# A change to a kernel

A Trainium2 kernel in raw Bass. Each change is traced through the code before it is run; then its result is given, and at the end why.

## The inputs

From the reference program:

~~~python
D_MODEL = 1024
BATCH = 1
SEQ = 256
DEPTH = 1
N_BRANCH = 4
BRANCH_WIDTH = 512
RWKV_HEADS = 8
RWKV_HEAD_DIM = BRANCH_WIDTH // RWKV_HEADS
RWKV_DECAY_RANK = 64
RWKV_ICL_RANK = 64
RWKV_VALUE_RANK = 32
RWKV_GATE_RANK = 128
RWKV_LNX_EPS = 64e-5
HGRN_HEADS = 4
HGRN_HEAD_DIM = BRANCH_WIDTH // HGRN_HEADS
MLSTM_HEADS = 4
MLSTM_HEAD_DIM = BRANCH_WIDTH // MLSTM_HEADS
CHUNK = 64
LRU_BLOCKS = 8
LRU_BLOCK_DIM = BRANCH_WIDTH // LRU_BLOCKS
LRU_C = 8.0
CONV_WIDTH = 4
N_EXPERTS = 32
TOP_K = 4
D_EXPERT = 1024
SWIGLU_LIMIT = 7.0
SWIGLU_ALPHA = 1.702
EXPERT_BLOCK = 128
D_PLE = 256
LN_EPS = 1e-5
NORM_EPS = 1e-6
DEEPNORM_ALPHA = (2 * DEPTH) ** 0.25
DEEPNORM_BETA = (8 * DEPTH) ** -0.25
RWKV_SPLITS = (BRANCH_WIDTH, BRANCH_WIDTH, BRANCH_WIDTH, RWKV_DECAY_RANK, RWKV_ICL_RANK, RWKV_GATE_RANK)
RWKV_COLS = 3 * BRANCH_WIDTH + RWKV_DECAY_RANK + RWKV_ICL_RANK + RWKV_GATE_RANK
HGRN_COLS = 4 * BRANCH_WIDTH
MLSTM_COLS = 4 * BRANCH_WIDTH + 2 * MLSTM_HEADS
def setup_inputs(seed=0):
    out = dict(first_inputs(seed))
    for name, value in second_inputs(seed + 1).items():
        if name != "x":
            out[name + "_2"] = value
    return out
def setup_inputs(seed=0):
    import zlib
    import numpy as np
    out = dict(_drawn_inputs(seed))
    spreads = {}
    factors = {'rwkv_w2': 4.174,
     'rwkv_a0': 3.367,
     'rwkv_k_k': 3.4,
     'rwkv_k_a': 3.491,
     'rwkv_lnx_g': 4.004,
     'rwkv_lnx_b': 6.003,
     'hgrn_norm_w': 3.9,
     'mlstm_conv_b': 5.312,
     'mlstm_i_bias': 200.0,
     'mlstm_norm_w': 3.444,
     'lru_bx': 22.247,
     'lru_ba': 37.956,
     'router_b': 2.779,
     'expert_b_gu': 8.0,
     'expert_b_down': 6.397,
     'ln2_b': 2.947,
     'norm_g_2': 3.534,
     'b_ada_2': 8.0,
     'pool_scale_2': 2.982}
    for name, (base, spread) in spreads.items():
        noise = np.random.default_rng([zlib.crc32(name.encode()), seed]).standard_normal(out[name].shape)
        drawn = base * np.exp(spread * noise) if base else spread * noise
        out[name] = jnp.asarray(drawn.astype(out[name].dtype))
    for name, factor in factors.items():
        out[name] = (out[name] * factor).astype(out[name].dtype)
    return out
~~~

## The kernel

This version passes the check below. Parts that the changes do not touch are left out, as marked.

~~~python
import numpy as np
import concourse.bass as bass
from concourse import mybir
from contextlib import ExitStack
F32 = mybir.dt.float32
I32 = mybir.dt.int32
ALU = mybir.AluOpType
ACT = mybir.ActivationFunctionType
AX = mybir.AxisListType
P = 128
T = 256
TT = T // P
D = 1024
KD = D // P
W = 512
# ... lines 16 to 21 left out
EXPERTS = 32
CAP = 64
# ... lines 24 to 29 left out
    at = 0
# ... lines 31 to 42 left out
        at, n = CONST[name]
# ... lines 44 to 56 left out
    at = CONST["level64"][0]
# ... lines 58 to 61 left out
def by_units(w, widths):
    rows = w.reshape(KD, P, -1).transpose(1, 0, 2)
# ... lines 64 to 66 left out
    at = C_COL + 4 * W + 8
# ... lines 68 to 87 left out
    at = 0
# ... lines 89 to 159 left out
def small_no(name):
    return SMALL.index(name)
def build(nc, ins, consts, outs):
    stack = ExitStack()
    with stack:
        arena = stack.enter_context(nc.sbuf_tensor("arena", [P, ARENA], F32))
        proj_bank = [stack.enter_context(nc.psum_tensor(f"proj{i}", [P, 512], F32)) for i in range(4)]
        small_bank = [stack.enter_context(nc.psum_tensor(f"small{i}", [P, 512], F32)) for i in range(4)]
# ... lines 168 to 171 left out
        def sig(name):
            if name not in signals:
                signals[name] = stack.enter_context(nc.semaphore(name.replace(" ", "_")))
            return signals[name]
        def room(at, *shape):
            n = int(np.prod(shape))
            v = arena[:, at:at + n]
            if len(shape) == 2:
                v = v.rearrange("p (a b) -> p a b", b=shape[1])
            if len(shape) == 3:
                v = v.rearrange("p (a b c) -> p a b c", b=shape[1], c=shape[2])
            return v
# ... lines 184 to 187 left out
        at = 0
# ... lines 189 to 192 left out
        MODT = room(at, 24); at += 24
        mod_a = room(at, 8); at += 8
        XTOK = room(at, TT, D); at += TT * D
        XT = room(at, KD, T); at += KD * T
# ... lines 197 to 199 left out
        SG = room(at, KD, T)
# ... lines 201 to 214 left out
        ident = c("ident")
        zeros = YT["D"].rearrange("p a b -> p (a b)")[:, 0:T]
        at = HIGH
# ... lines 218 to 228 left out
        at = LOW
# ... lines 230 to 236 left out
        rows = room(at, 8, T); at += 2048
# ... lines 238 to 246 left out
        at = HIGH
# ... lines 248 to 263 left out
        at = LOW
# ... lines 265 to 272 left out
        at = HIGH
# ... lines 274 to 289 left out
        at = LOW
        YSB, PTT = room(at, W), room(at, TT, T); at += W
# ... lines 292 to 301 left out
        base = room(at, TT, D); at += TT * D
        ln2g, ln2b = LN2[:, 0, :], LN2[:, 1, :]
# ... lines 304 to 324 left out
        gate_bank, up_bank, y_bank, x_bank = small_bank
# ... lines 326 to 330 left out
        at = LOW - 1024
        RELB = room(at, 24)[0:32]; at += 24
        HOT = room(at, BKT)[0:32]; at += BKT
        TAB = room(at, BKT)[0:24]; at += BKT
# ... lines 335 to 341 stand in the diff
        assert at + 96 <= FREE
        gateB = room(LOW - 2 * 1024, D)
        ADAROW = room(HIGH + 8300, 2, W)
        SEL = room(HIGH + 9580, 1)
        x2 = XTOK
        HT = XT
        factors = SG[:, 0:TT, 0:P]
        at = LOW
# ... lines 350 to 355 left out
        at = HIGH
# ... lines 357 to 385 left out
        def split_tokens(name):
# ... lines 387 to 389 left out
            return HT[:, 4 * j:4 * j + 4, i * P:i * P + P]
# ... lines 391 to 451 left out
        def unit2_source(name):
            if name.startswith("Wb2"):
                src = ins["w_attn_br_2" if name[-1] == "a" else "w_pool_br_2"][0]
                return src.rearrange("(k p) n -> p k n", p=P), (KW, D)
            if name.startswith("out2"):
                half = int(name[-1])
                return ins["w_out_2"][0, :, half * W:half * W + W].rearrange("(k p) n -> p k n", p=P), (KD, W)
            return ins["w_in_2"][:, KD * COL2[name]:KD * (COL2[name] + W)].rearrange("p (k n) -> p k n", n=W), (KD, W)
        def weights2(name):
            return room(ring(unit2_no(name) + slots[1]), *unit2_source(name)[1])
# ... lines 462 to 499 left out
        def _(sp):
# ... lines 501 to 503 left out
            for n, name in enumerate(UNITS):
# ... lines 505 to 507 left out
                if n == 0:
                    for q, ks in enumerate(FIRST):
                        sp.dma_start(XT[:, ks, :], consts["x_turned"][:, ks, :]).then_inc(sig(f"first_in_{q}"), 16)
# ... lines 511 to 517 left out
                if name == "Wb A":
                    sp.wait_ge(sig("small_full"), small_no("A U0 1") + 1)
                    expert_rows(0, 0, 0)
                    sp.wait_ge(sig("small_out"), small_no("A RkT 1") + 1)
                    sp.dma_start(extra, expert_unit(1, 3)[0][:, 0:3, :]).then_inc(sig("odd_in_3"), 16)
                if name == "out 1":
                    sp.wait_ge(sig("small_full"), small_no("A Y 1") + 1)
# ... lines 525 to 540 left out
            before_two = sp.value_load(total[0:1, 0:1], min_val=EXPERTS - 3, max_val=EXPERTS * T // CAP - 3)
# ... lines 542 to 546 left out
            def expert_block(i, odd):
                e = i % EXPERTS
                for u in range(2):
                    for half in range(2):
                        sp.wait_ge(sig("gu_used"), 4 * i + (2 * u + half - 3))
# ... lines 552 to 554 left out
                sp.wait_ge(sig("y_full"), i - 1)
                down_second(e, odd, slice(0, 3))
                sp.wait_ge(sig("y_full"), i)
                down_second(e, odd, slice(3, 4))
            sp.dma_start(more[:, 0:1, :], expert_unit(1, 2)[0][:, 0:1, :]).then_inc(sig("odd_in_2"), 16)
            for u in range(2):
                for half in range(2):
                    sp.wait_ge(sig("gu_used"), 2 * u + half + 1)
# ... lines 563 to 565 left out
            sp.wait_ge(sig("y_full"), 1)
            down_second(1, True, slice(3, 4))
            down_second(2, False, slice(0, 3))
            for u in range(2):
                for half in range(2):
                    sp.wait_ge(sig("gu_used"), 4 + 2 * u + half + 1)
                    expert_rows(2, u, half)
            def next_down_ahead(i, odd):
                sp.wait_ge(sig("down_used"), i)
                down_first(i + 1, not odd)
                sp.wait_ge(sig("y_full"), i)
                down_second(i % EXPERTS, odd, slice(3, 4))
                down_second(i + 1, not odd, slice(0, 3))
            next_down_ahead(2, False)
            for u in range(2):
                for half in range(2):
                    sp.wait_ge(sig("gu_used"), 8 + 2 * u + half + 1)
                    expert_rows(3, u, half)
            sp.wait_ge(sig("y_full"), 3)
            down_second(3, True, slice(3, 4))
            with sp.Fori(4, before_two + 1, 2) as i:
                expert_block(i, False)
                expert_block(i + 1, True)
            for odd in range(2):
                for u in range(2):
                    for half in range(2):
                        sp.wait_ge(sig("gu_used"), 4 * before_two + (4 * odd + 2 * u + half + 1))
                        expert_rows(EXPERTS - 2 + odd, u, half)
            for odd in range(2):
                sp.wait_ge(sig("down_used"), before_two + odd)
                down_first(EXPERTS - 2 + odd, odd)
                sp.wait_ge(sig("y_full"), before_two + odd)
                down_second(EXPERTS - 2 + odd, odd, slice(0, 3))
                sp.wait_ge(sig("y_full"), before_two + (odd + 1))
                down_second(EXPERTS - 2 + odd, odd, slice(3, 4), last=odd == 1)
# ... lines 601 to 610 stand in the diff
                if n >= 3:
                    sp.wait_ge(*unit2_used(UNITS2[n - 3]))
                if n == 3:
                    sp.wait_ge(sig("table_stored"), 16)
                    sp.wait_ge(sig("small_full"), small_no("ada rows 5") + 1)
                    tab = bass.AP(tensor=scratch.tensor, offset=P - 1, ap=[[24 * BKT - 1, P], [BKT, 24], [1, T]])
# ... lines 617 to 623 stand in the diff
                for half in range(2):
                    cols = slice(half * W, half * W + W)
                    sp.wait_ge(sig("final_right" if half else "final"), j + 1)
                    sp.dma_start(outs[0][0, j * P:(j + 1) * P, cols], x3g[:, j, cols]).then_inc(sig("stored"), 16)
            sp.wait_ge(sig("stored"), 16 * 2 * TT)
        @block.gpsimd
        def _(pool):
# ... lines 631 to 635 left out
            pool.wait_ge(sig("proj_full"), proj_no("D xr 1") + 1)
# ... lines 637 to 640 left out
            pool.wait_ge(sig("proj_full"), proj_no("C q 1") + 1)
# ... lines 642 to 648 left out
            pool.wait_ge(sig("proj_full"), proj_no("A g 1") + 1)
            for dst, src in ((RELB, ins["rel_bias_2"]), (HOT, consts["hot"]), (TAB, consts["mask"])):
                pool.dma_start(dst, src).then_inc(sig("table_loaded"), 16)
            for l in range(2, 6):
                pool.wait_ge(sig("NTm_early"), 4)
                pool.wait_ge(sig("small_full"), small_no(f"A X{l - 1} 1") + 1)
                pool.tensor_tensor(NTm, NT, along(c("level64", l * CH, l * CH + CH), 16), ALU.mult).then_inc(sig("NTm_ready"), 1)
            pool.wait_ge(sig("small_full"), small_no("Wb C 2") + 1)
# ... lines 657 to 668 left out
            pool.wait_ge(sig("small_out"), small_no("gate8") + 1)
# ... lines 670 to 672 left out
            pool.wait_ge(sig("small_full"), small_no("O 3") + 1)
# ... lines 674 to 676 left out
        def _(pe):
# ... lines 678 to 681 left out
            def proj(name):
                n = proj_no(name)
                if n >= 4:
                    pe.wait_ge(sig("proj_out"), n - 3)
                return proj_bank[n % 4]
            def small(name):
                n = small_no(name)
# ... lines 689 to 691 left out
            def ones_channels(what, banks=(0, 1)):
                w = unit(what)
                for b in banks:
# ... lines 695 to 702 left out
                    mm.then_inc(sig("proj_full"), 1)
            def ones_tokens(what, tiles_=range(TT)):
                w = unit(what)
                for j in tiles_:
# ... lines 707 to 709 left out
                    mm.then_inc(sig("proj_full"), 1)
# ... lines 711 to 720 left out
            def ada(i):
# ... lines 722 to 731 left out
            for q, ks in enumerate(FIRST):
                pe.wait_ge(sig(f"first_in_{q}"), 32)
# ... lines 734 to 737 left out
            mm.then_inc(sig("proj_full"), 1)
# ... lines 739 to 757 left out
            mm.then_inc(sig("proj_full"), 1)
            ones_tokens("C v", (0,))
            pe.wait_ge(sig("const_loaded"), 16)
            pe.wait_ge(sig("proj_out"), proj_no("C if rows") + 1)
            pe.matmul(proj("C if")[0:8, 0:T], c("eye32", 0, 8), ifC, start=True, stop=True).then_inc(sig("proj_full"), 1)
# ... lines 763 to 785 left out
            for n in range(4):
                j = n // 2
                ps = small(f"C num {n}")
                for odd in range(2):
                    h = 2 * (n % 2) + odd
                    o, cols = ps[:, odd * (P + 1):(odd + 1) * (P + 1)], slice(h * (P + 1), (h + 1) * (P + 1))
# ... lines 792 to 853 left out
            def copied(name, i):
                pe.wait_ge(sig("small_out"), small_no(f"A {name} {i}") + 1)
            def gate_quarter(what, quarter):
# ... lines 857 to 862 left out
                if m == 1:
                    mm.then_inc(sig("proj_full"), 1)
            def to_tokens(name, src):
                for i in range(2):
# ... lines 867 to 869 left out
                    mm.then_inc(sig("proj_full"), 1)
# ... lines 871 to 873 left out
            pe.wait_ge(sig("small_out"), small_no("B cross") + 1)
# ... lines 875 to 883 left out
            for i in range(2):
                banks = [proj(f"A {nm} {i}") for nm in "wa"]
                for m in range(2):
                    for ps, lo in zip(banks, (0, 64)):
                        mm = pe.matmul(ps[:, m * T:m * T + T], WA2[lo:lo + 64, (2 * i + m) * P:(2 * i + m + 1) * P], zmix[lo:lo + 64, 12, :],
                                       start=True, stop=True)
                        if m == 1:
                            mm.then_inc(sig("proj_full"), 1)
            for i in range(2):
# ... lines 893 to 895 left out
                mm.then_inc(sig("proj_full"), 1)
# ... lines 897 to 1079 left out
            def y_of_states(j):
                pe.wait_ge(sig("A_state"), 2 * j + 1)
                banks = [small(f"A Z {j} {odd}") for odd in range(2)]
                for pair_ in range(4):
                    cols = slice(pair_ * CH, pair_ * CH + CH)
# ... lines 1085 to 1092 left out
            def rows_of_y(j):
# ... lines 1094 to 1097 left out
                for h in range(8):
                    cols = slice(h * CH, h * CH + CH)
# ... lines 1100 to 1148 left out
            def logits(j):
                pe.wait_ge(sig("router_loaded"), 96)
                pe.wait_ge(sig("small_out"), small_no(f"x1 {j} 1") + 1)
# ... lines 1152 to 1160 left out
            def embedding(i):
# ... lines 1162 to 1170 left out
                if quarter:
                    mm.then_inc(sig("proj_full"), 1)
# ... lines 1173 to 1177 left out
            mm.then_inc(sig("proj_full"), 1)
# ... lines 1179 to 1220 left out
            before_two = pe.value_load(total[0:1, 0:1], min_val=EXPERTS - 3, max_val=EXPERTS * T // CAP - 3)
            pe.wait_ge(sig("small_out"), small_no("picked") + 1)
# ... lines 1223 to 1233 left out
            pe.nop().then_inc(sig("ptw_full"), 1)
            pe.wait_ge(sig("small_out"), small_no("xg") + 1)
# ... lines 1236 to 1239 left out
            def gate_and_up(i):
                pe.wait_ge(sig("xg_ready"), i + 1)
                for k in range(KD):
# ... lines 1243 to 1249 left out
                    if k % 2:
                        mm.then_inc(sig("gu_used"), 1)
# ... lines 1252 to 1267 left out
            def down(i, odd, bank, h, last=False):
# ... lines 1269 to 1284 left out
                mm.then_inc(sig("y_full"), 1)
            def expert_step(i, tile, odd, before=None, down_now=True, embedded=False):
                gate_and_up(i)
                if before != 0:
                    if before == 1:
                        pe.wait_ge(sig("proj_out"), proj_no("pp 3") + 1)
                    pe.wait_ge(sig("y_ready"), i)
# ... lines 1292 to 1298 left out
                gather(x_bank).then_inc(sig("gathered"), 1)
# ... lines 1300 to 1325 left out
            two_steps(26, before_two + 1, None)
            a, b = before_two + 1, before_two + 2
# ... lines 1328 to 1331 left out
            down(a, False, y_bank, HM)
            h_turned(b)
            pe.wait_ge(sig("y_ready"), b)
            scatter()
            slots_turned(b, up_bank)
            pe.wait_ge(sig("hm_ready"), b + 1)
            down(b, True, x_bank, HM_LAST, last=True)
            pe.wait_ge(sig("ptw_ready"), b + 2)
            pe.wait_ge(sig("last_y_ready"), 1)
            for j in range(TT):
                scatter((j,), counted=True)
            def unit2(name):
                n = unit2_no(name)
                pe.wait_ge(sig(f"unit2_in_{n % 3}"), 16 * (n // 3 + (n % 3 > 0)))
                return weights2(name)
            def channels2(what, banks=(0, 1)):
                w = unit2(what)
                for b in banks:
                    name = f"{what} {b}" if what[:2] != "g2" else f"{what[:-1]}{int(what[-1]) * 2 + b}"
                    ps = proj(name)
                    for m in range(2):
                        for k in range(KD):
                            mm = pe.matmul(ps[:, m * T:m * T + T], w[:, k, (2 * b + m) * P:(2 * b + m + 1) * P], HT[:, k, :],
                                           start=k == 0, stop=k == KD - 1)
                    mm.then_inc(sig("proj_full"), 1)
            def tokens2(what, tiles_=(0, 1)):
                w = unit2(what)
                for j in tiles_:
                    ps = proj(f"{what} {j}")
                    for k in range(KD):
                        mm = pe.matmul(ps[:, :], HT[:, k, j * P:j * P + P], w[:, k, :], start=k == 0, stop=k == KD - 1)
                    mm.then_inc(sig("proj_full"), 1)
# ... lines 1364 to 1372 left out
            def ada_rows2(i):
                pe.wait_ge(sig(f"ada_in_{i}"), 16)
                ps = small(f"ada rows {4 + i}")
                for k in range(KD):
                    g = k % 4
                    mm = pe.matmul(ps[32 * g:32 * g + 32, :], CB2[:, k, :], ADAW2[i][:, k, :], start=k < 4, stop=k >= 4, skip_group_check=True)
                mm.then_inc(sig("small_full"), 1)
# ... lines 1380 to 1389 stand in the diff
                for lo, full_ in ((0, "small_full"), (4, "proj_full")):
                    if lo and j == 0:
                        pe.wait_ge(sig("seam_ready"), 2)
                    ps = proj(f"H {j}") if lo else small(f"h {j}")
# ... lines 1394 to 1409 stand in the diff
                for m in range(4):
                    mm = pe.matmul(ps[:, m:m + 1], ADAROW2[:, i, m * P:m * P + P], SEL2, start=True, stop=True)
                mm.then_inc(sig("small_full"), 1)
            def split_product(u, bank, a_name, b_name, first):
                a, b = split_tokens(a_name), split_weights(u)[b_name]
                for m in range(2):
                    for k in range(4):
                        cols = slice(m * P, m * P + P)
                        lhs, rhs = (a[:, k, :], b[:, k, cols]) if SPLIT[u][0] == "V" else (b[:, k, cols], a[:, k, :])
                        mm = pe.matmul(split_bank(u, bank)[:, cols], lhs, rhs, start=first and m == 0 and k == 0, stop=k == 3, skip_group_check=True)
# ... lines 1420 to 1429 left out
            def split_unit(u):
# ... lines 1431 to 1447 left out
                for _ in range(2):
                    pe.nop().then_inc(sig("proj_full"), 1)
            pe.wait_ge(sig("proj_out"), proj_no("V0 0") + 1)
# ... lines 1451 to 1453 left out
            pe.wait_ge(sig("proj_out"), proj_no("V0 1") + 1)
            for u in range(len(SPLIT)):
                split_unit(u)
                if u == 0:
                    pe.wait_ge(sig("small_out"), small_no("ada 5") + 1)
                    pe.transpose(small("gate8")[0:8, 0:P], MODT[:, 16:24], ident).then_inc(sig("small_full"), 1)
            def scores(p, blocks):
                for b in blocks:
                    parts = (((0, 1, 0), (1, 1, 256)), ((2, 1, 0),), ((0, 0, 0), (1, 0, 128), (2, 0, 256)))[b]
                    banks = [proj(f"L {2 * p + odd} {b}") for odd in range(2)]
                    for g, j, at_ in parts:
                        n = T if j else P
                        for odd in range(2):
# ... lines 1467 to 1469 left out
                            if (g, j, at_) == parts[-1]:
                                mm.then_inc(sig("proj_full"), 1)
# ... lines 1472 to 1478 left out
            def fill_half(n, m):
# ... lines 1480 to 1485 left out
                if m == 1:
                    mm.then_inc(sig("proj_full"), 1)
# ... lines 1488 to 1490 left out
            def weighted(p):
                ps = small(f"O {p}")
                pe.wait_ge(sig("small_out"), small_no(f"T {2 * p + 1} 2") + 1)
# ... lines 1494 to 1542 left out
        def _(act):
            count = {}
            def do(ins_, s="act_chain"):
                count[s] = count.get(s, 0) + 1
                ins_.then_inc(sig(s), 1)
                act.wait_ge(sig(s), count[s])
            def out(name, dst, func=ACT.Copy, src=None):
                n = proj_no(name)
                act.wait_ge(sig("proj_full"), n + 1)
# ... lines 1552 to 1564 left out
            for q, ks in enumerate(FIRST):
                act.dma_start(weights("D xr")[:, 0, ks, :], unit_source("D xr")[0][:, 0, ks, :]).then_inc(sig(f"first_in_{q}"), 16)
# ... lines 1567 to 1593 left out
            act.dma_start(rows[0:4, 1, :], rows[4:8, 7, :]).then_inc(sig("f_moved"), 16)
# ... lines 1595 to 1609 left out
            def rsqrt(v, wait, s, n=1):
                act.wait_ge(sig(wait), n)
                do(act.activation(v, v, ACT.Ln))
                do(act.activation(v, v, ACT.Exp, scale=-0.5), s)
# ... lines 1614 to 1648 left out
            def low_rank(nm, dst, bias, i):
                n = proj_no(f"A {nm} {i}")
                act.wait_ge(sig("proj_full"), n + 1)
# ... lines 1652 to 1686 left out
            rsqrt(stA[:, 1, 0:8], "A_var", "A_rstd", 1)
            gates("A", 3, (2,))
            log_and_exp()
            rsqrt(stA[:, 1, 8:16], "A_var", "A_rstd", 2)
            gates("A", 3, (3,))
            log_and_exp()
            rsqrt(rs1[:, 0:1], "ln1_var", "ln1_rstd", 1)
            out("pT", PTT)
            rsqrt(rs1[:, 1:2], "ln1_var", "ln1_rstd", 2)
            def embedding(i):
                half, j = divmod(i, 2)
                out(f"pp {i}", base[:, j, half * W:half * W + W])
# ... lines 1699 to 1704 left out
            act.nop().then_inc(sig("ple_sig"), 1)
            def sigmoid_of_gate(i):
                act.wait_ge(sig("g_ready"), i + 1)
                act.activation(SGH, GH, ACT.Sigmoid, scale=1.702).then_inc(sig("sig_ready"), 1)
            def h_copied(i, h):
                act.wait_ge(sig("ht_full"), i + 1)
                act.activation(h.rearrange("p m s c -> p (m s c)"), gate_bank[:, :], ACT.Copy).then_inc(sig("hm_ready"), 1)
            def y_copied(i, bank):
                act.wait_ge(sig("y_full"), i + 1)
                act.activation(YSB, bank[:, :], ACT.Copy).then_inc(sig("y_ready"), 1)
            def expert_step(i, embed, down_now=True):
                sigmoid_of_gate(i)
                act.wait_ge(sig("gathered"), i + 2)
                act.activation(XR, x_bank[:, :], ACT.Copy).then_inc(sig("rows_ready"), 1)
                h_copied(i, HM)
                act.wait_ge(sig("rows_turned"), i + 1)
                act.activation(XG.rearrange("p m s c -> p (m s c)"), up_bank[:, :], ACT.Copy).then_inc(sig("xg_ready"), 1)
                if down_now:
                    y_copied(i, y_bank)
                if embed:
                    act.wait_ge(sig("ple_full"), i - 7)
                    act.wait_ge(sig("ple_mul"), i - 7)
                    act.activation(SGP, x_bank[:, 0:P], ACT.Sigmoid).then_inc(sig("ple_sig"), 1)
# ... lines 1728 to 1732 left out
            before_two = act.value_load(total[0:1, 0:1], min_val=EXPERTS - 3, max_val=EXPERTS * T // CAP - 3)
            with act.Fori(24, before_two + 1) as i:
                expert_step(i, False)
            a, b = before_two + 1, before_two + 2
            expert_step(a, False, down_now=False)
# ... lines 1738 to 1750 stand in the diff
                for m in range(4):
                    k = 4 + m
                    do(act.activation(HT[:, k, j * P:j * P + P], proj_bank[n % 4][:, m * P:m * P + P], ACT.Identity,
                                      scale=mod_a[:, k:k + 1], bias=MODT[:, k:k + 1]), "h_high")
                act.nop().then_inc(sig("proj_out"), 1)
            def ada_rows2(i):
                n = small_no(f"ada rows {4 + i}")
                act.wait_ge(sig("small_full"), n + 1)
                act.wait_ge(sig("small_out"), n)
                act.activation(ADAROW2[:, i, :], small_bank[n % 4][:, :], ACT.Copy).then_inc(sig("small_out"), 1)
            log_and_exp()
            rsqrt(rs2[:, 0:1], "ln2_var", "ln2_rstd", 1)
# ... lines 1763 to 1772 stand in the diff
                act.wait_ge(sig("split_full"), multiplied(after, u))
                src = split_bank(u, "U")[:, 0:T].rearrange("p (m n) -> p m n", m=2)
                act.activation(split_out(u, i, j), src, ACT.Copy).then_inc(sig("split_copied"), 1)
            split_copy(0, "P1", 0, 0)
# ... lines 1777 to 1782 left out
            def exponentials(h):
                act.wait_ge(sig("max_ready"), h + 1)
                for j, (lo, n) in enumerate(((0, 768), (768, 384))):
                    v = PB[h % 4][:, lo:lo + n]
                    act.activation(v, v, ACT.Exp, scale=0.125, bias=nmax[:, h % 2, j:j + 1],
                                   accum_out=den[:, h % 2, j:j + 1]).then_inc(sig("exp_done"), 1)
# ... lines 1789 to 1807 left out
            act.wait_ge(sig("small_full"), small_no("T 5 2") + 1)
# ... lines 1809 to 1813 left out
            act.wait_ge(sig("small_out"), small_no("Wb2a 3") + 1)
            log_and_exp()
            for j, pieces in enumerate(LAST):
                for m, (n, lo, hi) in enumerate(pieces):
                    act.wait_ge(sig("x3_ready"), n + 1)
                    do(act.activation(squares[:, j, lo:hi], x3[:, j, lo:hi], ACT.Square, accum_out=ss3[:, j, m:m + 1]), "squared")
                rsqrt(rs3[:, j:j + 1], "rms_var", "rms_rstd", TT + j + 1)
                act.activation(x3g[:, j, W:D], x3g[:, j, W:D], ACT.Copy, scale=rs3[:, j:j + 1]).then_inc(sig("final_right"), 1)
        @block.vector
        def _(dve):
            count = {}
            def do(ins_, s="dve_chain"):
                count[s] = count.get(s, 0) + 1
                ins_.then_inc(sig(s), 1)
                dve.wait_ge(sig(s), count[s])
            def full(name):
                n = small_no(name)
                dve.wait_ge(sig("small_full"), n + 1)
                assert count.get("small_out", 0) == n, (name, n, count.get("small_out", 0))
                return small_bank[n % 4]
            def tiles(ps, n=T):
                return ps[:, :].rearrange("p (a b) -> p a b", b=n)
            TTn, TS, STT = dve.tensor_tensor, dve.tensor_scalar, dve.scalar_tensor_tensor
            def merge(b, first, banks=range(4)):
                for i in banks:
# ... lines 1839 to 1846 left out
                    if i == 3:
                        dve.nop().then_inc(sig("merged"), 1)
            do(dve.memset(zeros, 0.0), "zeros_set")
            do(dve.memset(SEL, 1.0))
            def ada_sum(i):
                n = unit_no(f"ada {i}")
                dve.wait_ge(sig(f"unit_in_{n % 3}"), 16 * (n // 3 + 1))
                if i > 1:
                    dve.wait_ge(sig("small_full"), small_no(f"ada {i - 2}") + 1)
# ... lines 1856 to 1859 left out
            def ada(i):
# ... lines 1861 to 1883 left out
            dve.nop().then_inc(sig("D_conv"), 1)
# ... lines 1885 to 1893 left out
            dve.nop().then_inc(sig("D_gates"), 1)
# ... lines 1895 to 1926 left out
            def conv_qk():
                conv(qk, cz, lambda tap, m: pv("mlstm_conv_w", 8 * tap + m, 8 * tap + m + 1), lambda m: pv("mlstm_conv_b", m, m + 1), 8)
                dve.nop().then_inc(sig("C_conv"), 1)
# ... lines 1930 to 1942 left out
            dve.wait_ge(sig("small_full"), small_no("C col") + 1)
# ... lines 1944 to 1951 left out
            dve.nop().then_inc(sig("C_dist"), 1)
# ... lines 1953 to 1959 left out
            dve.nop().then_inc(sig("C_weights"), 1)
# ... lines 1961 to 1969 left out
            def differences(l):
# ... lines 1971 to 1973 left out
                if l > 1:
                    dve.wait_ge(sig("small_full"), small_no(f"B level {l - 2}") + 1)
# ... lines 1976 to 2001 left out
            def level(l):
# ... lines 2003 to 2005 left out
                dve.nop().then_inc(sig("B_level"), 1)
# ... lines 2007 to 2014 left out
            dve.nop().then_inc(sig("C_done"), 1)
# ... lines 2016 to 2026 left out
            def add_level(l):
# ... lines 2028 to 2035 left out
                for ch in range(2):
                    rows_, cols = slice(CH * ch, CH * ch + CH), slice(CH * ch, CH * ch + CH)
# ... lines 2038 to 2049 left out
            dve.nop().then_inc(sig("A_mixed"), 1)
# ... lines 2051 to 2060 left out
            dve.nop().then_inc(sig("A_kksum"), 1)
# ... lines 2062 to 2103 left out
            dve.nop().then_inc(sig("B_done"), 1)
# ... lines 2105 to 2108 left out
            for l in range(1, 5):
# ... lines 2110 to 2121 left out
                if l == 1:
# ... lines 2123 to 2125 left out
                    dve.nop().then_inc(sig("table_done"), 1)
# ... lines 2127 to 2134 left out
            dve.wait_ge(sig("small_full"), small_no("A DT5 1") + 1)
# ... lines 2136 to 2150 left out
            dve.nop().then_inc(sig("A_u"), 1)
            def u_rows(ch):
# ... lines 2153 to 2157 left out
                dve.nop().then_inc(sig("A_u"), 1)
            def state(ch):
# ... lines 2160 to 2167 left out
                dve.nop().then_inc(sig("A_state"), 1)
# ... lines 2169 to 2189 left out
            def y_gated(j):
                ps = full(f"A yT {j}")
                dve.wait_ge(sig("table_stored"), 16)
                cols = slice(j * P, j * P + P)
# ... lines 2194 to 2218 left out
            def normed(dst, v, rs, b, j, rstd, done):
                dve.wait_ge(sig(rstd), j + 1)
                do(STT(dst[:, j, :], v[:, j, :], rs[:, j:j + 1], b, ALU.mult, ALU.add), done)
            dve.wait_ge(sig("ln1_loaded"), 80)
            dve.wait_ge(sig("x_loaded"), 16)
            def residual(j, half_):
                cols = slice(half_ * W, half_ * W + W)
# ... lines 2226 to 2234 left out
            dve.nop().then_inc(sig("ptw_ready"), 1)
            dve.nop().then_inc(sig("ple_mul"), 1)
# ... lines 2237 to 2268 left out
            do(STT(rank, ps[:, 0:64].rearrange("p (a b) -> p a b", b=EXPERTS), 4096.0, sel, ALU.add, ALU.mult), "small_out")
            do(TS(rank, rank, -4096.0, None, ALU.add))
            def pick(dst, e, ready, weight):
                for j in range(TT):
                    if weight:
                        op = TS(dst[:, j, :].rearrange("p (s c) -> p s c", s=2), along(c("slot"), 2), rank[:, j, bass.ds(e, 1)], gates_[:, j, bass.ds(e, 1)], ALU.is_equal, ALU.mult)
                    else:
                        op = TS(dst[:, j, :], c("slot"), rank[:, j, bass.ds(e, 1)], None, ALU.is_equal)
# ... lines 2277 to 2279 left out
            do(TS(top[:, 1:2], top[:, 0:1], float(CAP), 1.0, ALU.is_gt, ALU.add))
            for n in (2, 3):
                do(STT(top[:, 1:2], top[:, 0:1], float(n * CAP), top[:, 1:2], ALU.is_gt, ALU.add))
            do(TS(total, top[:, 1:2], float(EXPERTS), -3.0, ALU.mult, ALU.add), "total_ready")
            do(dve.tensor_copy(XR, full("picked")[:, :]), "small_out")
            dve.nop().then_inc(sig("gathered"), 1)
            do(dve.tensor_copy(XG.rearrange("p m s c -> p (m s c)"), full("xg")[:, :]), "small_out")
            dve.nop().then_inc(sig("xg_ready"), 1)
            LINKS = 3
            def expert_step(i, tile, e=None, last=False):
# ... lines 2290 to 2298 left out
                then(TS(rank[:, :, bass.ds(e, 1)], rank[:, :, bass.ds(e, 1)], -float(CAP), None, ALU.add))
# ... lines 2300 to 2303 left out
                TS(GH, gate_bank[:, :], 7.0, None, ALU.min).then_inc(sig("g_ready"), 1)
                then(TS(UH, up_bank[:, :], 7.0, -7.0, ALU.min, ALU.max))
# ... lines 2306 to 2309 left out
                STT(GH, UH, 1.0, GH, ALU.add, ALU.mult).then_inc(sig("h_ready"), 1)
# ... lines 2311 to 2313 left out
                if tile is not None:
                    dve.wait_ge(sig("ple_sig"), i - 6)
                    v = base[:, tile, bass.ds((i % 8) * P, P)]
# ... lines 2317 to 2322 left out
            dve.wait_ge(sig("ple_mul"), 17)
            do(STT(base, x1, ALPHA, base, ALU.mult, ALU.add), "ple_mul")
            before_two = dve.value_load(total[0:1, 0:1], min_val=EXPERTS - 3, max_val=EXPERTS * T // CAP - 3)
            with dve.Fori(24, before_two + 1) as i:
                expert_step(i, None)
            expert_step(before_two + 1, None, EXPERTS - 2)
            expert_step(before_two + 2, None, EXPERTS - 1, last=True)
            dve.wait_ge(sig("y_full"), before_two + 3)
            do(dve.tensor_copy(CB2, over(PV2[:, 0:8], 32)))
            do(dve.tensor_reduce(SEL2, ident.rearrange("p (a b) -> p a b", b=32)[:, :, 0], AX.X, ALU.add), "seam_ready")
            dve.wait_ge(sig("ln2_loaded"), 32)
            def summed(j, half_):
# ... lines 2335 to 2345 stand in the diff
                    do(TS(HT[:, k, j * P:j * P + P], ps[:, k * P:k * P + P], mod_a[:, k:k + 1], MODT[:, k:k + 1], ALU.mult, ALU.add), "h_low")
                do(dve.nop(), "small_out")
            for half_ in range(2):
                dve.wait_ge(sig("experts_done"), half_ + 1)
# ... lines 2350 to 2359 stand in the diff
            x2_scaled(0)
            summed(1, 1)
            dve.nop().then_inc(sig("seam_ready"), 1)
            def rows_copied():
                count["small_out"] += 1
                dve.wait_ge(sig("small_out"), count["small_out"])
            rows_copied()
# ... lines 2367 to 2373 stand in the diff
            modulated(1)
            do(dve.memset(u0[:, :, 0:16], 0.0))
            dve.wait_ge(sig("h_high"), 4 * TT)
            for n, (a, b, op) in enumerate((("A21", "A22", ALU.add), ("S1", "A11", ALU.subtract), ("A11", "A21", ALU.subtract), ("A12", "S2", ALU.subtract))):
                do(TTn(split_tokens(f"S{n + 1}"), split_tokens(a), split_tokens(b), op), "split_sums")
# ... lines 2379 to 2392 left out
            def banks_free(u, banks):
                dve.wait_ge(sig("split_copied"), copied_out("C12", u))
                for _ in range(banks):
                    dve.nop().then_inc(sig("proj_out"), 1)
            split_weight_sums(0)
            split_add(0, "C11", "P2", "P2")
            ada(4)
            ada(5)
            for u in range(len(SPLIT)):
# ... lines 2402 to 2411 left out
                else:
                    banks_free(u, 1)
                    split_add(u, "C21", "P4", "P7")
                    dve.nop().then_inc(sig("proj_out"), 1)
            def biased(p, blocks):
                for b in blocks:
                    gs, lo, n = ((slice(0, 2), 0, T), (slice(2, 3), 2 * T, T), (slice(0, 3), 3 * T, P))[b]
                    for odd in range(2):
                        h = 2 * p + odd
                        m = proj_no(f"L {h} {b}")
                        dve.wait_ge(sig("proj_full"), m + 1)
# ... lines 2423 to 2428 left out
            def maxima(p):
                for odd in range(2):
                    for j, (lo, n) in enumerate(((0, 768), (768, 384))):
                        do(dve.tensor_reduce(nmax[:, odd, j:j + 1], PB[(2 * p + odd) % 4][:, lo:lo + n], AX.X, ALU.max))
                    do(TS(nmax[:, odd, 0:2], nmax[:, odd, 0:2], -0.125, None, ALU.mult), "max_ready")
# ... lines 2434 to 2436 left out
            def scaled(h):
# ... lines 2438 to 2440 left out
                for j, (lo, n) in enumerate(((0, 768), (768, 384))):
                    v = PB[h % 4][:, lo:lo + n]
                    do(TS(v, v, d[:, j:j + 1], None, ALU.mult), "scaled" if j else "dve_chain")
# ... lines 2444 to 2479 left out
            for i in range(2):
                ps = full(f"pool {i}")
                for m in range(2):
                    ct = 2 * i + m
                    do(STT(poolT[:, ct, :], ps[:, m * T:m * T + T], pv("pool_scale_2", ct, ct + 1), zp[:, ct, :], ALU.mult, ALU.mult),
                       "small_out" if m else "dve_chain")
            dve.nop().then_inc(sig("pool_done"), 1)
# ... lines 2487 to 2493 left out
                        do(TTn(m, m, g, ALU.add), "merged_P")
            dve.wait_ge(sig("spread_loaded"), 64)
            def last(j):
                for n, lo, hi in LAST[j]:
# ... lines 2498 to 2504 stand in the diff
                do(TS(x3g[:, j, 0:W], x3g[:, j, 0:W], rs3[:, j:j + 1], None, ALU.mult), "final")
            for j in range(TT):
                last(j)
def kernel(**inputs):
# ... lines 2509 to 2533 left out
~~~

## The check

Each version is built for the chip and then run in the instruction-level simulator with its race detector on. The run must end, and the outputs must be finite and agree with the reference within bounds. A version can fail by a data race, a semaphore race, a deadlock, NaN or inf, wrong values, a read of memory that it has not written, or a refusal by the build. The simulator fills memory that was never written with NaN and refuses most reads of bytes that still belong to an earlier tile.

## Change 1, to the kernel above

~~~diff
--- before.py
+++ after.py
@@ -335,7 +335,7 @@
         assert at <= LOW
         at = SMALLS
         G8 = room(at, P)[0:8]; at += P
-        st2 = room(at, 2, 12); mv2 = room(at + 24, 2, 2); rs2 = room(at + 28, 2); ss2 = room(at + 30, 2)
+        st2 = room(at, 2, 12); mv2 = room(at + 24, 2, 2); rs2 = room(at + 28, 2); ss2 = room(at + 34, 2, 2)
         rs3 = room(at + 32, 2); ss3 = room(at + 60, 2, 3)
         den = room(at + 44, 2, 4); nmax = room(at + 52, 2, 4)
         st1 = room(at + 66, 2, 12); mv1 = room(at + 90, 2, 2); rs1 = room(at + 94, 2)
@@ -601,10 +601,11 @@
             sp.wait_ge(sig("ple_full"), 16)
             sp.dma_start(ln2g, ins["ln2_g"][0].partition_broadcast(P)).then_inc(sig("ln2_loaded"), 16)
             sp.dma_start(ln2b, ins["ln2_b"][0].partition_broadcast(P)).then_inc(sig("ln2_loaded"), 16)
-            for i in range(2):
-                sp.wait_ge(sig("gu_used"), 4 * before_two + 12)
+            sp.wait_ge(sig("gu_used"), 4 * before_two + 12)
+            def ada_columns(i):
                 half = ins["w_ada_2"][0, :, (4 + i) * W:(5 + i) * W]
                 sp.dma_start(ADAW2[i], half.rearrange("(k p) n -> p k n", p=P)).then_inc(sig(f"ada_in_{i}"), 16)
+            ada_columns(0)
             for n, name in enumerate(UNITS2):
                 if n == 1:
                     sp.wait_ge(sig("y_full"), before_two + 3)
@@ -617,7 +618,8 @@
                     sp.dma_start(HK, tab).then_inc(sig("hankel_loaded"), 16)
                 if n == 0:
                     for m in range(4):
-                        sp.dma_start(weights2(name)[:, m::4, :], unit2_source(name)[0][:, m::4, :]).then_inc(sig(f"first_in_{m}"), 16)
+                        sp.dma_start(weights2(name)[:, 2 * m:2 * m + 2, :], unit2_source(name)[0][:, 2 * m:2 * m + 2, :]).then_inc(sig(f"first_in_{m}"), 16)
+                    ada_columns(1)
                     continue
                 sp.dma_start(weights2(name), unit2_source(name)[0]).then_inc(sig(f"unit2_in_{n % 3}"), 16)
             for j in range(TT):
@@ -1380,10 +1382,10 @@
             def busy(bank, n, cols=W):
                 for _ in range(n):
                     pe.matmul(bank[:, 0:cols], ident, CO[:, 0:cols], start=True, stop=True)
-            busy(gate_bank, 2)
+            busy(gate_bank, 3)
             pe.wait_ge(sig("seam_ready"), 1)
             ada_rows2(0)
-            busy(small_bank[small_no("ada rows 5") % 4], 3)
+            busy(small_bank[small_no("ada rows 5") % 4], 1)
             w = weights2("V0")
             for j in range(TT):
                 pe.wait_ge(sig("x2n_done"), j + 1)
@@ -1394,16 +1396,15 @@
                     for m in range(4):
                         mm = pe.matmul(ps[:, m * P:m * P + P], x2[:, j, (lo + m) * P:(lo + m + 1) * P], factors[:, j, :], start=True, stop=True)
                     mm.then_inc(sig(full_), 1)
+                ps = proj(f"V0 {j}")
+                for k in range(KD):
+                    if j == 0 and k % 2 == 0:
+                        pe.wait_ge(sig(f"first_in_{k // 2}"), 48)
+                    pe.wait_ge(sig("h_high" if k > 3 else "h_low"), 4 * j + k % 4 + 1)
+                    mm = pe.matmul(ps[:, :], HT[:, k, j * P:j * P + P], w[:, k, :], start=k == 0, stop=k == KD - 1)
+                mm.then_inc(sig("proj_full"), 1)
                 if j == 0:
                     ada_rows2(1)
-                ps = proj(f"V0 {j}")
-                for m in range(4):
-                    if j == 0:
-                        pe.wait_ge(sig(f"first_in_{m}"), 48)
-                    for k, piece in ((m, "h_low"), (4 + m, "h_high")):
-                        pe.wait_ge(sig(piece), 4 * j + m + 1)
-                        mm = pe.matmul(ps[:, :], HT[:, k, j * P:j * P + P], w[:, k, :], start=m == 0 and k == 0, stop=m == 3 and k > 3)
-                mm.then_inc(sig("proj_full"), 1)
             pe.wait_ge(sig("small_out"), small_no("ada rows 5") + 1)
             for i in range(2):
                 ps = small(f"ada {4 + i}")
@@ -1738,13 +1739,14 @@
             sigmoid_of_gate(b)
             y_copied(a, y_bank)
             h_copied(b, HM_LAST)
-            y_copied(b, x_bank)
-            act.wait_ge(sig("y_ready"), before_two + 3)
-            act.nop().then_inc(sig("last_y_ready"), 1)
+            act.wait_ge(sig("y_full"), b + 1)
+            act.activation(YSB, x_bank[:, :], ACT.Copy).then_inc(sig("last_y_ready"), 1)
             def squares_of_x2(j):
-                act.wait_ge(sig("x2_done"), j + 1)
-                do(act.activation(base[:, j, :], x2[:, j, :], ACT.Square, accum_out=ss2[:, j:j + 1]), "squared")
-                rsqrt(ss2[:, j:j + 1], "rms_var", "rms_rstd", j + 1)
+                for half_ in range(2):
+                    cols = slice(half_ * W, half_ * W + W)
+                    act.wait_ge(sig("x2_done"), 2 * j + half_ + 1)
+                    do(act.activation(base[:, j, cols], x2[:, j, cols], ACT.Square, scale=1.0 / 32.0, accum_out=ss2[:, j, half_:half_ + 1]), "squared")
+                rsqrt(ss2[:, j, 0:1], "rms_var", "rms_rstd", j + 1)
             def modulated(j):
                 n = proj_no(f"H {j}")
                 act.wait_ge(sig("proj_full"), n + 1)
@@ -1763,10 +1765,10 @@
             squares_of_x2(0)
             ada_rows2(0)
             modulated(0)
-            ada_rows2(1)
             rsqrt(rs2[:, 1:2], "ln2_var", "ln2_rstd", 2)
             squares_of_x2(1)
             out("V0 0", vK[0][:, 0, :])
+            ada_rows2(1)
             modulated(1)
             out("V0 1", vK[0][:, 1, :])
             def split_copy(u, after, i, j):
@@ -2335,11 +2337,11 @@
                 dve.wait_ge(sig("experts_done"), 2 * j + half_ + 1)
                 do(dve.tensor_copy(base[:, j, half_ * W:half_ * W + W], acc_bank[2 * j + half_][:, :]))
             def rms(j):
-                dve.wait_ge(sig("squared"), j + 1)
-                do(TS(ss2[:, j:j + 1], ss2[:, j:j + 1], 1.0 / D, 1e-6, ALU.mult, ALU.add), "rms_var")
+                dve.wait_ge(sig("squared"), 2 * j + 2)
+                do(TS(ss2[:, j, 0:1], ss2[:, j, 0:1], ss2[:, j, 1:2], 1e-6, ALU.add, ALU.add), "rms_var")
             def x2_scaled(j):
                 dve.wait_ge(sig("rms_rstd"), j + 1)
-                do(TS(factors[:, j, :], ident, ss2[:, j:j + 1], None, ALU.mult), "x2n_done")
+                do(TS(factors[:, j, :], ident, ss2[:, j, 0:1], None, ALU.mult), "x2n_done")
             def modulated(j):
                 ps = full(f"h {j}")
                 for k in range(4):
@@ -2350,10 +2352,14 @@
                 do(dve.bn_stats(st2[:, 0, 6 * half_:6 * half_ + 6], acc_bank[half_][:, :]))
             do(dve.bn_aggr(mv2[:, 0, :], st2[:, 0, :]))
             do(TS(rs2[:, 0:1], mv2[:, 0, 1:2], 1e-5, None, ALU.add), "ln2_var")
+            def normed_half(j, half_):
+                cols = slice(half_ * W, half_ * W + W)
+                dve.wait_ge(sig("ln2_rstd"), j + 1)
+                do(STT(x2[:, j, cols], base[:, j, cols], rs2[:, j:j + 1], ln2b[:, cols], ALU.mult, ALU.add), "x2_done")
             for half_ in range(2):
                 cols = slice(half_ * W, half_ * W + W)
                 do(STT(base[:, 0, cols], acc_bank[half_][:, :], mv2[:, 0, 0:1], ln2g[:, cols], ALU.subtract, ALU.mult))
-            normed(x2, base, rs2, ln2b, 0, "ln2_rstd", "x2_done")
+                normed_half(0, half_)
             summed(1, 0)
             rms(0)
             half_stats(base, st2, 1, 0)
@@ -2367,7 +2373,8 @@
             modulated(0)
             half_stats(base, st2, 1, 1)
             centred(base, st2, mv2, rs2, ln2g, 1, "ln2_var")
-            normed(x2, base, rs2, ln2b, 1, "ln2_rstd", "x2_done")
+            normed_half(1, 0)
+            normed_half(1, 1)
             rms(1)
             x2_scaled(1)
             rows_copied()
@@ -2498,7 +2505,7 @@
                     do(TTn(x3[:, j, lo:hi], full(f"mix2 {n}")[:, 0:hi - lo], gateB[:, lo:hi], ALU.mult), "small_out")
                     do(TTn(x3[:, j, lo:hi], x3[:, j, lo:hi], x2[:, j, lo:hi], ALU.add), "x3_ready")
                     do(TTn(x3g[:, j, lo:hi], x3[:, j, lo:hi], fing[:, lo:hi], ALU.mult))
-                dve.wait_ge(sig("squared"), TT + n + 1)
+                dve.wait_ge(sig("squared"), 2 * TT + n + 1)
                 do(dve.tensor_reduce(rs3[:, j:j + 1], ss3[:, j, 0:len(LAST[j])], AX.X, ALU.add))
                 do(TS(rs3[:, j:j + 1], rs3[:, j:j + 1], 1.0 / D, 1e-6, ALU.mult, ALU.add), "rms_var")
                 dve.wait_ge(sig("rms_rstd"), TT + j + 1)
~~~

### Trace

1. Hunks in order.
- Layout: `ss2` moves from `at + 30` (2 words) to `room(at + 34, 2, 2)`.
- SP: `ada_columns(0)` goes before the unit loop and `ada_columns(1)` after the four V0 pieces. V0 pieces become `2m:2m+2`. Touches `ADAW2`, `first_in_m`, `ada_in_i`.
- PE: `busy(gate_bank, 3)` and one busy matmul on the "ada rows 5" bank. V0 runs k in order, and `ada_rows2(1)` follows V0 0.
- ACT: the last y copy increments `last_y_ready` directly. Squares are taken by halves with scale 1/32. `ada_rows2(1)` moves behind `out("V0 0")`.
- DVE: `rms` adds two partial sums, `x2_scaled` reads `ss2[:, j, 0:1]`, and `normed_half` replaces `normed` for x2. The final `squared` wait rises to `2 * TT + n + 1`.

2. Layout in words from `SMALLS + P`: `st2` 0..24, `mv2` 24..28, `rs2` 28..30, `rs3` 32..34, `ss2` 34..38, `den` 44..52, `nmax` 52..60, `ss3` 60..66, `st1` 66..90, `mv1` 90..94, `rs1` 94..96. The new range meets none of these, and `assert at + 96 <= FREE` still covers it. A view in an omitted line could only add an unseen overlap.

3. SP queue. Does `ADAW2[1]` still arrive behind a protecting wait? `gu_used >= 4 * before_two + 12` is now waited once, ahead of both loads in program order. For n = 0 the V0 DMAs go out, then `ada_columns(1)`, then `continue`; the `y_full` wait at n = 1 comes later and delays neither. Each `first_in_m` gets its third 16 as before (32 from the start, 48 now). Piece m = 0 carries k 0,1 and m = 3 carries k 6,7.

4. PE V0 weights. At `j == 0`, k = 0, 2, 4, 6 wait on `first_in_0..3` at 48, and k = 1, 3, 5, 7 use the same piece. HT waits: k = 0 needs `h_low` 1, k = 3 needs 4, k = 4 needs `h_high` 1, k = 7 needs 4. For j = 1 the values are 5..8 on each. Each engine increments its signal four times per j, in m or k order. `start=k == 0` and `stop=k == KD - 1` form one group over one bank, so all eight products are summed.

5. Busy matmuls. Can the third write to `gate_bank` race with the last ACT or DVE read? PE has passed `hm_ready >= b + 1`, incremented by ACT's copy from `gate_bank`, and that copy follows DVE's h in the chain. The other bank receives fewer writes than before. PE later overwrites it itself in `ada_rows2(1)`, whose first matmuls in each row quadrant (`start=k < 4`) restart the bits there.

6. Small bank order. DVE's `full` asserts its count. Its calls are `rows_copied`, `modulated(0)`, `rows_copied`, `modulated(1)`, which gives ada rows 4, h 0, ada rows 5, h 1. PE issues ada rows 4, h 0, (H 0, V0 0), ada rows 5, h 1, so `small_full` still counts those names. Proj order stays H 0, V0 0, H 1, V0 1.

7. Could the ACT move close a cycle? ACT waits at `out("V0 0")` with rows 5 uncopied. PE's V0 0 needs `first_in_*`, `h_low` 4 and `h_high` 4. ACT's `modulated(0)` is earlier, and DVE's `modulated(0)` needs only rows 4. V0 0 therefore finishes. PE then issues rows 5, needing `ada_in_1` and an old bank release. ACT copies rows 5 once `small_out` has h 0, and DVE's second `rows_copied` passes.
PE for j = 1 waits `x2n_done >= 2`. DVE issues that before the second `rows_copied`, needing `squared` 4 and `rms_rstd` 2. ACT gives both before `out("V0 0")`. H 1 then feeds ACT's `modulated(1)`. No cycle.

8. Does writing `vK[0]` before the rows 5 product matter? Formerly ACT waited for rows 5 before `out("V0 0", ...)`; now PE may read `ADAW2[1]` after ACT writes `vK[0][:, 0, :]`. If those ranges overlapped this would be a fault. The definitions of `vK`, `ADAW2` and `ADAROW2` are left out. The printed overlap guard is at n = 3, where SP waits `small_full` for "ada rows 5" before loading `HK`, and that wait counts the moved product. Nothing printed puts `vK` there, so this stays a residual risk.

9. Last y copy. `a = before_two + 1`, `b = before_two + 2`. `y_copied(a)` brings `y_ready` to a + 1 = b, and PE's last printed wait is `pe.wait_ge(sig("y_ready"), b)`. The removed wait on `before_two + 3` was ACT's own; no printed line needs b + 1. The activation waits `y_full >= b + 1`, and its completion increments `last_y_ready`, so PE's `last_y_ready >= 1` orders the YSB write before the final scatter.
Is the WAR on YSB held? PE issued `scatter()` of a's rows before `down(b)`. The Trainium skill's TensorE page says MATMULs complete in program order, so `y_full` of b implies those reads ended.

10. Square halves. `x2_done` is now counted 1, 2 for tile 0 and 3, 4 for tile 1. ACT waits `2 * j + half_ + 1`: 1, 2, 3, 4. `squared` becomes 4 in all, and `rms` waits 2 and 4. The final square n then raises it to 4 + n + 1, matching `2 * TT + n + 1`.
Value: (x/32)² = x²/1024 = x²/D, so the old factor 1/D is included. `TS(..., ss2[:, j, 1:2], 1e-6, ALU.add, ALU.add)` is first + second + eps. The pointer is a `[P, 1]` fp32 operand beside an immediate, which the Trainium skill's VectorE page allows.

11. WAR and WAW on `base`. ACT writes squares into `base[:, 0, 0:512]` after `x2_done` 1, whose instruction was the last DVE read of those columns. Meanwhile DVE writes and reads `base[:, 0, 512:1024]`, which is disjoint. ACT's second half waits 2. DVE's `summed(1, 0)` touches `base[:, 1, :]`. For tile 1, `centred` writes the row before both `normed_half(1, ·)`, so waits 3 and 4 cover it.

12. RAW in `normed_half(0, 0)`: the centred half finished through `do`, and `ln2_rstd >= 1` comes from ACT after `ln2_var` 1. ACT's rsqrt needs nothing from x2, so placing this wait between the two centrings cannot block. The half 1 STT reads `acc_bank[1]` later than before, but PE's first `H 0` write waits `seam_ready >= 2`, incremented after `summed(1, 1)`. No bank conflict arises there.

13. PE reads `x2[:, j, ...]` after `x2n_done`, which DVE issues after both halves completed and after `rms_rstd`. `factors` uses `ss2[:, j, 0:1]`, which ACT has finished transforming. ACT rewrites no other `ss2` word of that tile.

14. Weighing. Semaphore totals, the mean-square arithmetic, k slices and the engine wait graph all close. The riskiest new access is the ACT write of half 0 squares into `base[:, 0, 0:512]` while DVE works on that tile; `act.wait_ge(sig("x2_done"), 2 * j + half_ + 1)` closes it. What remains is the unseen placement of `vK[0]` against `ADAW2[1]`. A pass is the forecast, with a data race as the alternative.

Verdict before the run: it passes the check (chance of passing: 82 in 100).

### Result

The version passed the check. It also gave the right result on a Trainium2 chip.

## Why change 1 passed

A near version failed with a data race:

~~~text
PsumBankConflict: PSUM bank conflict (core 0): Activation READ(small3) and the earlier DVE READ(small3) both use PSUM bank 7, partitions 0-31, and nothing orders them: the earlier instruction is DVE instruction #823 and engine Activation is only synchronized with DVE instructions through #821.
Prior Instruction I-8179 : DVE TensorCopy wait:S[y_full]>=R[DVE_tmp_8148] out=[dt.float32@arena_set+16424:[[56272, 128], [1, 256]]] in=[dt.float32@small3_set+256:[[512, 128], [1, 256]]]  update:S[last_y_ready]++1
[cut]
~~~

From that version to this one:

~~~diff
--- before.py
+++ after.py
@@ -1340,5 +1340,5 @@
             down(b, True, x_bank, HM_LAST, last=True)
             pe.wait_ge(sig("ptw_ready"), b + 2)
-            pe.wait_ge(sig("last_y_ready"), 2)
+            pe.wait_ge(sig("last_y_ready"), 1)
             for j in range(TT):
                 scatter((j,), counted=True)
@@ -1741,5 +1741,5 @@
             h_copied(b, HM_LAST)
             act.wait_ge(sig("y_full"), b + 1)
-            act.activation(YSB[:, 0:T], x_bank[:, 0:T], ACT.Copy).then_inc(sig("last_y_ready"), 1)
+            act.activation(YSB, x_bank[:, :], ACT.Copy).then_inc(sig("last_y_ready"), 1)
             def squares_of_x2(j):
                 for half_ in range(2):
@@ -2331,5 +2331,4 @@
             expert_step(before_two + 2, None, EXPERTS - 1, last=True)
             dve.wait_ge(sig("y_full"), before_two + 3)
-            dve.tensor_copy(YSB[:, T:W], x_bank[:, T:W]).then_inc(sig("last_y_ready"), 1)
             do(dve.tensor_copy(CB2, over(PV2[:, 0:8], 32)))
             do(dve.tensor_reduce(SEL2, ident.rearrange("p (a b) -> p a b", b=32)[:, :, 0], AX.X, ALU.add), "seam_ready")
~~~

The easiest place to break is the last copy out of `x_bank`. The near version shared it: ACT copied `x_bank[:, 0:T]` and DVE copied `x_bank[:, T:W]`, both behind `y_full` only, and PE waited for `last_y_ready` 2. The message names DVE instruction #823, the TensorCopy that updates `last_y_ready`, against an Activation READ of small3, and says that ACT is synchronized with DVE only through #821. The Activation is likely the other half of that copy, since it is not named by its instruction. Disjoint columns do not help. The rule comes from the message and agrees with the Trainium skill's PSUM page: ScalarE and VectorE must not touch one bank and quadrant together, two reads included.

In the passing version `act.activation(YSB, x_bank[:, :], ACT.Copy)` is the only printed reader of that last product. It waits `y_full >= b + 1`, and its own completion raises `last_y_ready` to 1, which PE awaits before the final scatter, so the shorter signal path still covers all of `YSB`. The earlier scatter's reads of `YSB` end before `down(b)` completes, because MATMULs complete in order. The halved squares also hold: `x2_done` 1 to 4, `squared` 2 and 4, and scale 1/32 squared gives 1/1024.

The trace in hindsight. The forecast was right. Step 9 decided it: it tied `y_full >= b + 1`, the whole-row copy and `last_y_ready >= 1` together. It did not ask whether another engine reads `x_bank` at that moment, which is the hazard that the near version met. Step 8 rested on left-out definitions of `vK` and `ADAW2`; the pass settles that doubt for the simulator's race detector, and the chip run gave the right result. Steps 5 and 12 leaned on left-out lines for `h_turned` and the identity of `acc_bank`. Step 5 also closed its second bank by fewer writes, where PE's wait on `last_y_ready` is the stronger ground if that bank is `x_bank`.

To carry over. When a copy out of a PSUM bank is split or moved between ScalarE and VectorE, check that the two engines' accesses to that bank and quadrant are ordered, even when both only read and their columns are disjoint. A shared wait on the producing matmul does not order them.
